# A change to a kernel

A Trainium2 kernel in raw Bass. Each change is traced through the code before it is run; then its result is given, and at the end why.

## The inputs

From the reference program:

~~~python
D_MODEL = 1024
BATCH = 1
SEQ = 512
DEPTH = 2
GRID_W = 64
CTX_LEN = 256
N_MOD = 9
FFN_DIM = 256 * ((8 * D_MODEL // 3 + 255) // 256)
SSD_P = 64
SSD_HEADS = D_MODEL // SSD_P
SSD_DI = SSD_HEADS * SSD_P
SSD_G = 2
SSD_N = 128
D_CONV = 5
CONV_CH = SSD_DI + 2 * SSD_G * SSD_N
CHUNK = 128
MLA_DN = 128
MLA_DR = 64
MLA_DV = 128
MLA_HEADS = D_MODEL // MLA_DV
MLA_Q_RANK = 3 * D_MODEL // 8
MLA_KV_RANK = D_MODEL // 4
GQA_HD = 64
GQA_HQ = D_MODEL // GQA_HD
GQA_HKV = GQA_HQ // 4
GQA_REP = GQA_HQ // GQA_HKV
WINDOW = 128
QBLK = 128
ROPE_BASE = 10000.0
EPS = 1e-6
N_EVEN = (DEPTH + 1) // 2
N_ODD = DEPTH // 2
_E0 = SSD_DI
_E1 = _E0 + CONV_CH
_E2 = _E1 + 2 * SSD_HEADS
_E3 = _E2 + MLA_Q_RANK
_E4 = _E3 + MLA_KV_RANK
E_SPLITS = [_E0, _E1, _E2, _E3, _E4]
E_IN = _E4 + MLA_DR
MIX_E = SSD_DI + MLA_HEADS * MLA_DV
O_SPLITS = [GQA_HQ * GQA_HD, GQA_HQ * GQA_HD + GQA_HKV * GQA_HD]
O_IN = GQA_HQ * GQA_HD + 2 * GQA_HKV * GQA_HD
F32 = jnp.float32
~~~

The reference program's inputs, by name, type and shape:

~~~text
x: float32 [1, 512, 1024]
c: float32 [1, 1024]
ctx: float32 [1, 256, 1024]
c_ctx: float32 [1024]
w_mod: float32 [2, 1024, 9216]
b_mod: float32 [2, 9216]
w_ff1_in: float32 [2, 1024, 5632]
w_ff1_out: float32 [2, 2816, 1024]
w_ff2_in: float32 [2, 1024, 5632]
w_ff2_out: float32 [2, 2816, 1024]
w_in_e: float32 [1, 1024, 3296]
conv_w: float32 [1, 5, 1536]
conv_b: float32 [1, 1536]
dt_bias: float32 [1, 2, 16]
a_log: float32 [1, 2, 16]
d_skip: float32 [1, 16]
ssd_norm: float32 [1, 1024]
mla_qa_norm: float32 [1, 384]
w_qb: float32 [1, 384, 1536]
mla_kv_norm: float32 [1, 256]
w_kvb: float32 [1, 256, 2048]
mla_qn_norm: float32 [1, 128]
mla_qr_norm: float32 [1, 64]
mla_kn_norm: float32 [1, 128]
mla_kr_norm: float32 [1, 64]
w_out_e: float32 [1, 2048, 1024]
w_in_o: float32 [1, 1024, 1536]
gqa_q_norm: float32 [1, 64]
gqa_k_norm: float32 [1, 64]
sink: float32 [1, 16]
w_out_o: float32 [1, 1024, 1024]
~~~

## The kernel

This version passes the check below. Parts that the changes do not touch are left out, as marked.

~~~python
from contextlib import ExitStack
import numpy as np
import concourse.bass as bass
from concourse import mybir
F32 = mybir.dt.float32
F32R = mybir.dt.float32r
ACT = mybir.ActivationFunctionType
ALU = mybir.AluOpType
AX = mybir.AxisListType.X
P = 128
D = 1024
DB = D // P
SEQ, CTX = 512, 256
T = SEQ + CTX
GRID_W = 64
LN_EXP = "natural_log_exp_and_others"
FFN = 2816
FB = FFN // P
EPS = 1e-6
NT = T // P
SEGS = ((0, SEQ, 0), (SEQ, T, 1))
Z0, XBC0, DT0, QA0, CKV0, KR0 = 0, 1024, 2560, 2592, 2976, 3232
HEADS, SP = 16, 64
MH, DN, DR, DV = 8, 128, 64, 128
QH, KVH, HD = 16, 4, 64
PART = (8, 8, 6)
RING = 4
SLOT = 8 * P
C_ID, C_ONE, C_BLK, C_UF, C_UB, C_TF, C_TB, C_MP, C_MN, C_SW, C_COS, C_SIN = (
    0, 128, 256, 384, 512, 640, 768, 896, 1024, 1152, 1280, 1792)
C_ALL = 2304
NEG = -1.0e30
VA_MOD, VA_C, VA_CC, VA_N = 0, 72, 80, 88
VB_MOD, VB_SSD, VB_QA, VB_KV, VB_QN, VB_KN, VB_QR, VB_KR, VB_GQ, VB_GK, VB_CB, VB_N = (
    0, 72, 80, 83, 85, 86, 87, 88, 89, 90, 91, 103)
VC_N = 60
# ... lines 37 to 87 left out
def build(nc, a, out):
# ... lines 89 to 91 left out
    with ExitStack() as ctx:
        def sb(name, cols):
            return ctx.enter_context(nc.sbuf_tensor(name, [P, cols], F32))
        def sem(name):
            return ctx.enter_context(nc.semaphore(name))
        ps = ctx.enter_context(nc.psum_tensor("ps", [P, 4096], F32))
        def pair(p, n=T):
            return ps[:, 1024 * p:1024 * p + n]
        HALF = T // 2
        def cuts(t):
            return [(c0, c0 + HALF) for c0 in (0, HALF)] if t == T else [(0, t)]
        def ps_at(p, c0, c1):
            b = c0 // HALF
            return ps[:, 1024 * p + 512 * b + c0 - HALF * b:1024 * p + 512 * b + c1 - HALF * b]
        def halves(p):
            return ps[:, 1024 * p:1024 * p + 1024].rearrange("p (b c) -> p b c", b=2)[:, :, 0:HALF]
        def two(x):
            return x.rearrange("p (b c) -> p b c", b=2)
        def bank(b, c0=0, c1=512):
            return ps[:, 512 * b + c0:512 * b + c1]
        h_sb = sb("h_sb", DB * T)
        arena = -(-nc.sbuf_base // 32) * 32
        def at(name, first, cols, dt=F32):
            return nc.alloc_sbuf_tensor_at(name, [P, cols], dt, offset=arena + 4 * first)
        u_sb = at("u_sb", 0, 8 * T)
# ... lines 117 to 121 left out
        m_sum = at("m_sum", 37 * T, 6 * D)
# ... lines 123 to 138 left out
        PADC = T + 8
# ... lines 140 to 147 left out
        WIN = 10 * P
# ... lines 149 to 162 left out
        def blocks_(x, t=T):
            return x[:, :].rearrange("p (b t) -> p b t", t=t)
# ... lines 165 to 176 left out
        def c_(at, n=P):
            return cst[:, at:at + n]
        ident, ones, blk64 = c_(C_ID), c_(C_ONE), c_(C_BLK)
        eps = small[:, 0:1]
        dtb, alog, aexp = small[0:32, 1:2], small[0:32, 2:3], small[0:32, 3:4]
        xin = u_sb[:, :].rearrange("p (n d) -> p n d", d=D)
        xtok = xin
        rows = rows[:, :].rearrange("p (n d) -> p n d", d=P)
        vt = vt[:, :].rearrange("p (n d) -> p n d", d=D)
        gv, btok = (x[:, :].rearrange("p (n d) -> p n d", d=256) for x in (gv, btok))
        btok_all, dtk_all = btok.rearrange("p n d -> p (n d)"), dtk[:, :]
        st = st[:, :].rearrange("p (d k n) -> p d k n", d=2, k=5)
        xdt = xdt[:, :].rearrange("p (b d n) -> p b d n", b=2, d=2)
        xw = xdt[:, 0, :, :]
        rr = rr[:, :].rearrange("p (b d n) -> p b d n", b=2, d=2)
        ee, mf = (x[:, :].rearrange("p (b n) -> p b n", b=2) for x in (ee, mf))
        gg = gg[:, :].rearrange("p (c d n) -> p c d n", c=NT, d=2)
        dtk = dtk[:, :].rearrange("p (k c h) -> p k c h", k=2, c=NT)
        dec = dec[:, :]
        wdt = wdt[:, :].rearrange("p (d c h) -> p d c h", d=2, c=NT)
        dcb = dec[:, 192:384].rearrange("p (c h) -> p c h", c=NT)
        kept = nc.dram_tensor("kept_u", (2, DB, P, T), F32R, kind="Internal").ap()
        const_in, x_in, rows_in = sem("const_in"), sem("x_in"), sem("rows_in")
        w_full = [sem(f"w_full{i}") for i in range(RING)]
        w_used = sem("w_used")
        eps_set = sem("eps_set")
        vec_t, vec_done, sc_done = sem("vec_t"), sem("vec_done"), sem("sc_done")
        xt_done, h_loaded = sem("xt_done"), sem("h_loaded")
        c_in = sem("c_in")
        m_full = [sem("m_full0"), sem("m_full1")]
        m_came = [sem(f"m_came{i}") for i in range(8)]
        m_used, m_mm, mod_raw, mod_done = sem("m_used"), sem("m_mm"), sem("mod_raw"), sem("mod_done")
        n_sq, n_ss, n_ln, n_rs, n_t, n_u = (sem("n_" + s) for s in ("sq", "ss", "ln", "rs", "t", "u"))
        n_lo, n_ac = sem("n_lo"), sem("n_ac")
        u_kept, u_back = sem("u_kept"), sem("u_back")
        hn_hi, hn_lo, at_oh, y_rnd, y_low = sem("hn_hi"), sem("hn_lo"), sem("at_oh"), sem("y_rnd"), sem("y_low")
        w_split_hi, w_split_lo = sem("w_split_hi"), sem("w_split_lo")
        f_silu, f_prod, f_hi, f_lo = sem("f_silu"), sem("f_prod"), sem("f_hi"), sem("f_lo")
        o_res = sem("o_res")
        hn_sq, hn_raw, hn_ss, hn_ln, hn_rs, hn_n, hn_rp, hn_sin, hn_cos, hn_fin = (
            sem("hn_" + s) for s in ("sq", "raw", "ss", "ln", "rs", "n", "rp", "sin", "cos", "fin"))
        v_mm, v_done = sem("v_mm"), sem("v_done")
        at_sc, at_m0, at_nm, at_ex, at_ri, at_pn, at_tr, at_pt, at_pv, at_o = (
            sem("at_" + s) for s in ("sc", "m0", "nm", "ex", "ri", "pn", "tr", "pt", "pv", "o"))
        kk_two, wn_tail = sem("kk_two"), sem("wn_tail")
        wn_sc, wn_mk, wn_mx, wn_m, wn_nm, wn_sk, wn_ex, wn_es, wn_l, wn_ri, wn_n0, wn_n1, wn_tr, wn_pt, wn_pv, wn_hi, wn_lo = (
            sem("wn_" + s) for s in ("sc", "mk", "mx", "m", "nm", "sk", "ex", "es", "l", "ri", "n0", "n1", "tr", "pt", "pv",
                                     "hi", "lo"))
        pj_ev = sem("pj_ev")
        cv_pad, cv_tap, cv_out, pad_zero = sem("cv_pad"), sem("cv_tap"), sem("cv_out"), sem("pad_zero")
        dt_abs, dt_exp, dt_ln, dt_dt, dt_da = (sem("dt_" + s) for s in ("abs", "exp", "ln", "dt", "da"))
        a_exp = sem("a_exp")
        tk_dt, tk_dtc, tk_x, tk_xc, tk_b, tk_bc = (sem("tk_" + s) for s in ("dt", "dtc", "x", "xc", "b", "bc"))
        dc_mm, dc_exp, dc_w = sem("dc_mm"), sem("dc_exp"), sem("dc_w")
        s_xw, s_mm, s_dec, s_st = sem("s_xw"), sem("s_mm"), sem("s_dec"), sem("s_st")
        g_mm, g_done = sem("g_mm"), sem("g_done")
        y_xdt, y_r, y_seg, y_sum, y_in, y_exp, y_e, y_m, y_t, y_s, y_x, y_mm, y_out = (
            sem("y_" + s) for s in ("xdt", "r", "seg", "sum", "in", "exp", "e", "m", "t", "s", "x", "mm", "out"))
        m_z, m_sq, m_ss, m_ln, m_rs, m_y = (sem("m_" + s) for s in ("z", "sq", "ss", "ln", "rs", "y"))
        out_t, out_c, out_st = sem("out_t"), sem("out_c"), sem("out_st")
        rk = lambda w: w.rearrange("(k p) n -> p k n", p=P)
        w_mod = [rk(a["w_mod"][l]) for l in range(2)]
# ... lines 239 to 243 left out
        def slot(s, k, m=P):
            return ring[:, s * SLOT:s * SLOT + k * m].rearrange("p (k m) -> p k m", m=m)
        class Filler:
            def __init__(self, sp):
                self.sp, self.n = sp, 0
            def put(self, parts, i=None, per=0, c=0):
# ... lines 250 to 253 left out
                else:
                    v = i * per + (self.n + c - RING + 1)
                    if not isinstance(v, int) or v > 0:
                        self.sp.wait_ge(w_used, v)
                for dst, src in parts(s):
                    self.sp.dma_start(dst, src).then_inc(w_full[s], 16)
                if i is None:
                    self.n += 1
        def landed(eng, n):
            eng.wait_ge(w_full[n % RING], 16 * LANDED[n])
        def block(w, k0, k, c0, m=P):
            return lambda s: [(slot(s, k, m), w[:, k0:k0 + k, bass.ds(c0, m)])]
        OUT = [(w_oute, 8, 8, T, 1, (o_hi, o_lo)), (w_oute, 0, 8, T, 1, (y_hi, y_lo)), (w_outo, 0, 8, SEQ, 4, (go_hi, go_lo))]
        FF_NORM = [0, 2, 3, 5]
        FF_T = [T, T, T, SEQ]
        PARTS = range(len(PART))
# ... lines 270 to 272 left out
        R_MLA, R_SSD, R_GQA = 0, 1, 2
        R_FF = lambda i_f, part: 3 + len(PART) * i_f + part
        RUN = ([R_FF(0, x) for x in PARTS] + [R_MLA, R_SSD] + [R_FF(1, x) for x in PARTS]
               + [R_FF(2, x) for x in PARTS] + [R_GQA] + [R_FF(3, x) for x in PARTS])
        RES = {r: DB * i for i, r in enumerate(RUN)}
        MODS = {(0, 0): [(0, 2), (1, 1), (1, 0)], (0, 1): [(1, 2), (2, 2)], (0, 2): [(2, 1), (2, 0)],
                (1, 0): [(3, 1), (3, 0), (3, 2)], (1, 1): [(4, 2)], (1, 2): [(4, 1), (4, 0)],
                (2, 0): [(5, 2)], (2, 2): [(5, 1), (5, 0)]}
        NORM_BY = {R_FF(0, 2): 1, R_SSD: 2, R_FF(1, 2): 3, R_FF(2, 2): 4, R_GQA: 5}
        MODS_AT = {1: (0, 2), 3: (1, 2), 4: (2, 2)}
        SEAM_BANK = {1: 4, 3: 2, 4: 4}
        JOBS = [(0, 1), (0, 0)] + [x for key in sorted(MODS) for x in MODS[key]]
        JOB = {x: i for i, x in enumerate(JOBS)}
        PIECES, n_first = {}, 16
        n_piece = n_first
        for key in sorted(MODS):
# ... lines 289 to 293 left out
        def sync_out(f, r):
            w, k0, nk = OUT[r][:3]
            with f.sp.Fori(1, DB // RING + 1) as i:
                for dd in range(-RING, 0):
                    f.put(block(w, k0, nk, i * (RING * P) + dd * P), i, RING, dd)
            f.n += DB
        BASE = {}
        n_ = 0
        def ff_names(i_f):
            return [x for part in PARTS for x in (("ffi", i_f, part), ("out", R_FF(i_f, part)))]
# ... lines 304 to 321 left out
        LANDED = []
        for i in range(n_):
            LANDED.append(transfers[i] + (LANDED[i - RING] if i >= RING else 0))
        FH = {(i_f, part): FB * i_f + sum(PART[:part]) for i_f in range(4) for part in PARTS}
        WIDE = [SLOT] * n_
# ... lines 327 to 333 left out
        def act_split(act, n):
            landed(act, n)
            if n > 1:
                act.wait_ge(w_used, n - 1)
            act.copy(w_hi[:, (n % 2) * SLOT:(n % 2) * SLOT + WIDE[n]],
                     ring[:, (n % RING) * SLOT:(n % RING) * SLOT + WIDE[n]]).then_inc(w_split_hi, 1)
        def act_split_in(act, i, c, base):
            n = base + c
            act.wait_ge(w_full[n % RING], i * 16 + 16 * LANDED[n])
            act.wait_ge(w_used, i * RING + (n - 1))
            act.copy(w_hi[:, (n % 2) * SLOT:(n % 2) * SLOT + SLOT],
                     ring[:, (n % RING) * SLOT:(n % RING) * SLOT + SLOT]).then_inc(w_split_hi, 1)
        def dve_split(dve, n, i=0):
            if isinstance(i, int):
                n, i = n + RING * i, 0
            dve.wait_ge(w_split_hi, i * RING + (n + 1))
            b, s = (n % 2) * SLOT, (n % RING) * SLOT
            dve.tensor_tensor(w_lo[:, b:b + WIDE[n]], ring[:, s:s + WIDE[n]], w_hi[:, b:b + WIDE[n]],
                              ALU.subtract).then_inc(w_split_lo, 1)
        def three_products(pe, p, n, k, hi, lo, t, start, stop, whole=False):
            wh, wl = (w[:, (n % 2) * SLOT + P * k:(n % 2) * SLOT + P * k + P] for w in (w_hi, w_lo))
            halved = t == T and not whole
            cs = cuts(t) if halved else [(c0, min(t, c0 + 512)) for c0 in range(0, t, 512)]
            for i, (w, x) in enumerate(((wh, hi), (wh, lo), (wl, hi))):
                for c0, c1 in cs:
                    mm = pe.matmul(ps_at(p, c0, c1) if halved else pair(p)[:, c0:c1], w, x[:, c0:c1],
                                   start=start and i == 0, stop=stop and i == 2)
            return mm
        def read_as(p, x, t):
            return (two(x), halves(p)) if t == T else (x, pair(p, t))
        def mod_group(g):
            return mod[:, 48 * g:48 * g + 48].rearrange("p (q d s) -> p q d s", q=3, d=8)
        def bmod(g):
            v = va if g < 3 else vb
            return v[:, g % 3 * 24:g % 3 * 24 + 24].rearrange("p (q d) -> p q d", q=3)
        NORM_T = [T, T, T, T, T, SEQ]
        NORM_RUN = range(6)
        NEXT = [("ffi", 0, 0), "even", ("ffi", 1, 0), ("ffi", 2, 0), "odd", ("ffi", 3, 0)]
        NORM_AFTER = [None, R_FF(0, 2), R_SSD, R_FF(1, 2), R_FF(2, 2), R_GQA]
        def h_ready(eng, n, d):
            if n == 0:
                eng.wait_ge(h_loaded, d + 1)
            else:
                eng.wait_ge(o_res, RES[NORM_AFTER[n]] + d + 1)
        def act_square(act, n, d):
# ... lines 379 to 383 left out
            else:
                first = 6 * (n - 1)
                if d < 2:
                    act.wait_ge(n_ss, 7 + n)
                    if first:
                        act.wait_ge(n_ac, first)
                else:
                    act.wait_ge(n_ac, first + max(1, d - 2))
            act.activation(sqn[:, d % 2, :t], h[:, d, :t], ACT.Square).then_inc(n_sq, 1)
        def pool_squares(pool, n):
            t = NORM_T[n]
            for d in range(1, DB - 1):
                pool.wait_ge(n_sq, 8 * n + d + 1)
                if d > 1:
                    pool.wait_ge(n_ac, 6 * (n - 1) + d - 1)
                pool.tensor_tensor(acc[:, :t], sqn[:, 0, :t] if d == 1 else acc[:, :t], sqn[:, d % 2, :t],
                                   ALU.add).then_inc(n_ac, 1)
        def act_norm(act, n):
            t = NORM_T[n]
# ... lines 403 to 419 left out
        def act_shift(act, n, run, d):
            t = NORM_T[n]
            act.wait_ge(n_t, 8 * run + d + 1)
            for t0, t1, s in SEGS:
                if t0 < t:
                    x = act.activation(u_hi[:, d, t0:t1], hid_f[:, d % 2, t0:t1], ACT.Identity,
                                       bias=mod_group(n)[:, 0, d, s:s + 1])
            x.then_inc(n_u, 1)
# ... lines 428 to 448 left out
        def dve_norm(dve, n):
# ... lines 450 to 453 left out
            dve.wait_ge(n_rs, n + 1)
            dve.wait_ge(mod_done, max(JOB[n, 0], JOB[n, 1]) + 1)
            for q in range(DB + 1):
                if q < DB:
# ... lines 458 to 461 left out
                if q == 6 and n in MODS_AT:
                    for slot_, job in enumerate(MODS[MODS_AT[n]]):
                        dve_mod(dve, job, slot_, SEAM_BANK[n])
        def dve_scale(dve, n, run, d):
            t = NORM_T[n]
            if d >= 2:
                dve.wait_ge(n_lo, 8 * run + d - 1)
            for t0, t1, s in SEGS:
                if t0 < t:
                    x = dve.scalar_tensor_tensor(out=hid_f[:, d % 2, t0:t1], in0=h[:, d, t0:t1],
                                                 scalar=mod_group(n)[:, 1, d, s:s + 1],
                                                 in1=rsn[:, t0:t1], op0=ALU.mult, op1=ALU.mult)
            x.then_inc(n_t, 1)
        def dve_low(dve, n, run, d):
            t = NORM_T[n]
            dve.wait_ge(n_u, 8 * run + d + 1)
            for t0, t1, s in SEGS:
                if t0 < t:
                    x = dve.scalar_tensor_tensor(out=u_lo[:, d, t0:t1], in0=hid_f[:, d % 2, t0:t1],
                                                 scalar=mod_group(n)[:, 0, d, s:s + 1],
                                                 in1=u_hi[:, d, t0:t1], op0=ALU.add, op1=ALU.subtract)
            x.then_inc(n_lo, 1)
        def mod_src(x, k):
            g, q = x
            return w_mod[g // 3][:, k, (g % 3 * 3 + q) * D:(g % 3 * 3 + q + 1) * D]
        def pool_mod_first(pool):
            for n in range(n_first):
                if n >= 8:
                    pool.wait_ge(m_used, n - 7)
                pool.dma_start(m_first[:, D * (n % 8):D * (n % 8) + D],
                               mod_src(JOBS[n // DB], n % DB)).then_inc(m_came[n % 8], 16)
        def pool_keep(pool):
            for d in range(DB):
                pool.wait_ge(n_lo, 8 * NORM_RUN[1] + d + 1)
                for e, x in enumerate((u_hi, u_lo)):
                    pool.dma_start(kept[e, d], x[:, d, :]).then_inc(u_kept, 16)
        def pool_fetch(pool):
            pool.wait_ge(u_kept, 32 * DB)
            pool.wait_ge(at_o, n_mla)
            for d in range(DB):
                for e, x in enumerate((u_hi, u_lo)):
                    pool.dma_start(x[:, d, :], kept[e, d]).then_inc(u_back, 16)
        def pool_mod(pool, i_f, part):
            if part == 0:
                pool.wait_ge(n_t, 8 * (NORM_RUN[FF_NORM[i_f]] + 1))
            for n, x, k, _ in PIECES[i_f, part]:
                if n >= n_first + 2:
                    pool.wait_ge(m_used, n - 1)
                pool.dma_start(m_in[:, D * (n % 2):D * (n % 2) + D], mod_src(x, k)).then_inc(m_full[n % 2], 16)
        def m_add(dve, w, k, slot_):
            for s in range(2):
                at_, by = m_sum[:, D * (2 * slot_ + s):D * (2 * slot_ + s) + D], sc[:, 2 * k + s:2 * k + s + 1]
                if k:
                    x = dve.scalar_tensor_tensor(out=at_, in0=w, scalar=by, in1=at_, op0=ALU.mult, op1=ALU.add)
                else:
                    x = dve.tensor_scalar(at_, w, by, None, ALU.mult)
            x.then_inc(m_used, 1)
        def dve_mod_first(dve, job):
            for k in range(DB):
                n = DB * job + k
                if n == 0:
                    dve.wait_ge(sc_done, 1)
                if k:
                    dve.wait_ge(m_used, n)
                dve.wait_ge(m_came[n % 8], 16 * (n // 8 + 1))
                m_add(dve, m_first[:, D * (n % 8):D * (n % 8) + D], k, job)
        def dve_mod_piece(dve, n, x, k, slot_, first, jobs):
            if k:
                dve.wait_ge(m_used, n - jobs + 1)
            elif first:
                dve.wait_ge(m_mm, first)
            dve.wait_ge(m_full[n % 2], 16 * ((n - n_first) // 2 + 1))
            m_add(dve, m_in[:, D * (n % 2):D * (n % 2) + D], k, slot_)
        def pe_mod(pe, x, slot_, used, first=4):
            pe.wait_ge(m_used, used)
            q = x[1]
            for d in range(DB):
                for s in range(2):
                    c0 = 16 * q + 2 * d + s
                    mm = pe.matmul(bank(first + slot_, c0, c0 + 1), m_sum[:, D * (2 * slot_ + s) + P * d:D * (2 * slot_ + s) + P * d + P],
                                   ones[:, 0:1], start=True, stop=True)
            mm.then_inc(m_mm, 1)
        def dve_mod(dve, x, slot_, first=4):
            g, q = x
            dve.wait_ge(m_mm, JOB[x] + 1)
            raw = bank(first + slot_, 16 * q, 16 * q + 16).rearrange("p (d s) -> p d s", s=2)
            m = mod_group(g)
            for s in range(2):
                y = dve.scalar_tensor_tensor(out=m[:, q, :, s], in0=raw[:, :, s],
                                             scalar=1.0 if q == 1 else 0.0, in1=bmod(g)[:, q, :],
                                             op0=ALU.add, op1=ALU.add)
            y.then_inc(mod_raw, 1)
            dve.wait_ge(mod_raw, JOB[x] + 1)
            dve.tensor_scalar(m[:, q, :, :], m[:, q, :, :], 0.5 if q == 2 and g % 3 != 1 else 1.0, None,
                              ALU.mult).then_inc(mod_done, 1)
        def sync_ffi(f, i_f, part):
            def body(i):
                for jj in range(2):
                    for up in range(2):
                        col = up * FFN + (sum(PART[:part]) + jj) * P
                        f.put(block(w_ffi[i_f], 0, 8, i * (2 * P) + col), i, 4, 2 * jj + up)
            body(0)
            with f.sp.Fori(1, PART[part] // 2) as i:
                body(i)
            f.n += 2 * PART[part]
        def pe_ffi(pe, i_f, part):
            t, b, m = FF_T[i_f], FH[i_f, part], BASE["ffi", i_f, part]
            if part:
                pe.wait_ge(o_res, RES[R_FF(i_f, part - 1)] + DB - 1)
            def body(i):
                for jj in range(2):
                    if isinstance(i, int) and jj == 0 and part == 0:
                        for k in range(DB + 1):
                            for up in range(2):
                                kk = k - up
                                if k == 0 and up == 0 or k == 1 and up == 1:
                                    v = b - 1
                                    if v > 0:
                                        pe.wait_ge((f_silu, f_prod)[up], v)
# ... lines 581 to 588 left out
                        continue
                    if isinstance(i, int) and jj == 1 and part == 0 and FF_NORM[i_f] in MODS_AT:
                        pe.wait_ge(mod_raw, JOB[MODS[MODS_AT[FF_NORM[i_f]]][-1]] + 1)
                    if part and isinstance(i, int) and jj == 1:
                        pe.wait_ge(o_res, RES[R_FF(i_f, part - 1)] + DB)
                    for up, sem_ in ((0, f_silu), (1, f_prod)):
                        v = b + jj - 1
                        if not isinstance(i, int):
                            pe.wait_ge(sem_, i * 2 + v)
                        elif v > 0:
# ... lines 599 to 607 left out
        def act_ffi(act, i_f, part):
            t, n, b = FF_T[i_f], BASE["ffi", i_f, part], FH[i_f, part]
            def body(i):
                for jj in range(2):
                    for up in range(2):
                        c = 2 * jj + up
                        if not part and isinstance(i, int) and not i and c < 3:
                            continue
                        if isinstance(i, int):
                            act_split(act, n + c)
                        else:
                            act_split_in(act, i, c, n)
                    if not isinstance(i, int) or jj:
                        round_hidden(act, i * 2 + (jj - 1), 1 - jj, i * 2 + (b + jj), t)
                    if not part and isinstance(i, int) and not i and not jj:
# ... lines 623 to 636 left out
        def round_hidden(act, j, q, done, t):
            act.wait_ge(f_prod, done)
            dst = hid_hi[:, j:j + 1, :t] if isinstance(j, int) else hid_hi[:, bass.ds(j, 1), :t]
            act.copy(dst, hid_f[:, q:q + 1, :t]).then_inc(f_hi, 1)
        def mods_used(i_f, part):
            return PIECES[i_f, part][-1][0] + 1
        def dve_prod(dve, q, t):
            if t == T:
                return dve.tensor_tensor(two(hid_f[:, q, :]), two(hid_f[:, q, :]), halves(2 + q), ALU.mult)
            return dve.tensor_tensor(hid_f[:, q, :t], hid_f[:, q, :t], pair(2 + q, t), ALU.mult)
        def dve_ffi(dve, i_f, part):
            pieces = PIECES.get((i_f, part))
            t, n, b = FF_T[i_f], BASE["ffi", i_f, part], FH[i_f, part]
            rounds = PART[part]
            def mods(i, jj, spot):
                if pieces is None:
                    return
                late = 0 if part else 3
                spots, u = 3 * rounds - late, (2 * i + jj) * 3 + spot - late
                jobs = len(MODS[i_f, part])
                for piece in pieces[u * len(pieces) // spots:(u + 1) * len(pieces) // spots] if u >= 0 else []:
                    dve_mod_piece(dve, *piece, JOB[MODS[i_f, part][0]], jobs)
            def body(i):
                for jj in range(2):
# ... lines 661 to 671 left out
                    if part or not isinstance(i, int) or i or jj:
                        dve_split(dve, n + 2 * jj + 1, i)
                    mods(i, jj, 1)
                    if not isinstance(j, int) or j >= 0:
                        dve.wait_ge(f_hi, i * 2 + (b + jj))
                        d = (lambda x: x[:, j:j + 1, :t] if isinstance(j, int) else x[:, bass.ds(j, 1), :t])
                        dve.tensor_tensor(d(hid_lo), hid_f[:, q:q + 1, :t], d(hid_hi), ALU.subtract).then_inc(f_lo, 1)
                    mods(i, jj, 2)
            if pieces is not None:
                for i in range(PART[part] // 2):
                    body(i)
# ... lines 683 to 686 left out
        def act_out(act, r):
            w, k0, nk, t, g, src = OUT[r]
            n = NORM_BY.get(r)
            if n:
                act.preload_act_table_set(LN_EXP)
            for d in range(2 if r < 3 else 0, DB):
                act_split(act, BASE["out", r] + d)
                if r >= 3 and d == 1:
                    round_hidden(act, nk - 1, (nk - 1) % 2, FH[src] + nk, t)
                if n and d >= 2:
                    act_square(act, n, d - 2)
        def dve_out_ff(dve, r):
# ... lines 699 to 701 left out
            for x in range(DB if last else DB + 2):
# ... lines 703 to 708 left out
                if x == 1:
                    dve.wait_ge(f_hi, FH[i_f, part] + nk)
                    dve.tensor_tensor(hid_lo[:, nk - 1, :t], hid_f[:, q, :t], hid_hi[:, nk - 1, :t],
                                      ALU.subtract).then_inc(f_lo, 1)
                jobs = [] if last else MODS.get((i_f, part), [])
                if jobs and x == 2:
                    dve_mod(dve, jobs[0], 0)
                    dve.wait_ge(mod_done, JOB[jobs[0]] + 1)
                if x == DB + 1 and part + 1 < len(PART):
                    dve_split(dve, BASE["ffi", i_f, part + 1])
                if x >= 2:
                    dve_residual(dve, r, x - 2)
                if x == 6:
                    for slot_, job in enumerate(jobs):
                        if slot_:
                            dve_mod(dve, job, slot_)
        def pe_out(pe, r):
            w, k0, nk, t, g, src = OUT[r]
            ff = r >= 3
            if ff:
                pe.wait_ge(f_lo, FH[src] + nk - 1)
            mods = MODS.get(src, []) if ff and r not in NORM_BY else []
            hi, lo = (hid_hi, hid_lo) if ff else src
            for d in range(DB):
                if RES[r] + d > 1:
                    pe.wait_ge(o_res, RES[r] + d - 1)
                n = BASE["out", r] + d
                pe.wait_ge(w_split_lo, n + 1)
                for k in range(nk):
                    if ff and d == 0 and k == nk - 1:
                        pe.wait_ge(f_lo, FH[src] + nk)
                    if r == R_SSD and d == 0:
                        pe.wait_ge(y_low, k + 1)
                    mm = three_products(pe, d % 2, n, k, hi[:, k], lo[:, k], t, k == 0, k == nk - 1)
                mm.then_inc(w_used, 1)
                if d < len(mods):
                    pe_mod(pe, mods[d], d, mods_used(*src))
        def dve_residual(dve, r, d):
            t, g = OUT[r][3:5]
            dve.wait_ge(w_used, BASE["out", r] + d + 1)
            whole = t < T
            for t0, t1, s in SEGS if whole else ((0, HALF, 0), (HALF, SEQ, 0), (SEQ, T, 1)):
                if t0 < t:
                    x = dve.scalar_tensor_tensor(out=h[:, d, t0:t1],
                                                 in0=pair(d % 2)[:, t0:t1] if whole else ps_at(d % 2, t0, t1),
                                                 scalar=mod_group(g)[:, 2, d, s:s + 1],
                                                 in1=h[:, d, t0:t1], op0=ALU.mult, op1=ALU.add)
            x.then_inc(o_res, 1)
        def dve_out(dve, r):
            b = BASE["out", r]
            for d in range(DB):
                if d + 2 < DB:
                    dve_split(dve, b + d + 2)
                dve_residual(dve, r, d)
        GAIN = {"qn": VB_QN, "kn": VB_KN, "qr": VB_QR, "kr": VB_KR, "gq": VB_GQ, "gk": VB_GK}
        WIDTH = {"qa": 384, "ckv": 256, "kr": 64, "qn": 128, "kn": 128, "qr": 64, "gk": 64, "gq": 64}
        DST = {"qa": qa, "ckv": ckv, "qn": qn, "kn": kn, "qr": qr, "gk": gk, "gq": gq}
        def dst_of(it):
            if it["kind"] == "gk":
                return gk[:, 2 * it["i"], :]
            return kr if it["kind"] == "kr" else DST[it["kind"]][:, it["i"], :]
        def gain_of(it):
            k = {"qa": VB_QA + it["i"], "ckv": VB_KV + it["i"]}.get(it["kind"], GAIN.get(it["kind"]))
            return vb[:, k:k + 1]
        def item_chunk(it):
            kind, i = it["kind"], it["i"]
            if kind == "qa":
# ... lines 776 to 791 left out
        def item_in(it):
            return {"qn": (3, qa_hi, qa_lo), "qr": (3, qa_hi, qa_lo),
                    "kn": (2, ckv_hi, ckv_lo)}.get(it["kind"], (8, u_hi, u_lo))
        def sync_items(f, m0, m1):
            for m in range(m0, m1):
                f.put(item_chunk(items[m]))
        def pe_items(pe, m0, m1, norm_n):
            base = BASE["even" if m0 == 0 else "odd"]
            for q in range(m0, m1 + 2):
# ... lines 801 to 826 left out
                if m0 <= m < m1:
                    it = items[m]
                    pe.wait_ge(hn_sq, m + 1)
                    if m == m0:
                        pe.wait_ge(mod_raw, JOB[MODS[MODS_AT[norm_n]][-1]] + 1)
                    if it["start"] and it["norm"] > 0:
                        pe.wait_ge(hn_ln, it["norm"])
# ... lines 834 to 839 left out
                if m0 <= m < m1 and items[m]["rope"]:
                    it = items[m]
                    pe.wait_ge(hn_n, it["norm"] + 1)
                    if it["nrope"] > 0:
                        pe.wait_ge(hn_sin, it["nrope"])
                    pe.matmul(bank(6), c_(C_SW), dst_of(it)[:, 0:SEQ], start=True, stop=True).then_inc(hn_rp, 1)
        def act_items(act, m0, m1, base):
            act.preload_act_table_set(LN_EXP)
            for q in range(m0, m1 + 1):
                if q < m1:
# ... lines 850 to 855 left out
                    dst, src = read_as(q % 2, sqh[:, q % 2, :t], t)
                    act.activation(dst, src, ACT.Square).then_inc(hn_sq, 1)
                    if it["kind"] == "kn" and it["i"] == 0:
                        act.wait_ge(u_kept, 32 * DB)
                    dst, src = read_as(q % 2, dst_of(it)[:, :t], t)
                    act.activation(dst, src, ACT.Identity, scale=gain_of(it)).then_inc(hn_raw, 1)
                m = q - 1
                if m0 <= m and items[m]["stop"]:
# ... lines 864 to 878 left out
        def dve_items(dve, m0, m1):
            base = BASE["even" if m0 == 0 else "odd"]
            for m in range(m0, m1 + 1):
                if m < m1:
                    dve_split(dve, base + m - m0 + 2)
                    if items[m]["stop"]:
                        dve_head_norm(dve, m)
                if m > m0 and items[m - 1]["rope"]:
                    dve_rope(dve, items[m - 1])
# ... lines 888 to 902 left out
        def dve_rope(dve, it):
            nr = it["nrope"]
            d, tmp = dst_of(it)[:, 0:SEQ], rope_t[:, :]
            dve.wait_ge(hn_rp, nr + 1)
            if nr:
                dve.wait_ge(hn_fin, nr)
            dve.tensor_tensor(tmp, cst[:, C_SIN:C_SIN + SEQ], bank(6), ALU.mult).then_inc(hn_sin, 1)
            dve.tensor_tensor(d, d, cst[:, C_COS:C_COS + SEQ], ALU.mult).then_inc(hn_cos, 1)
            dve.wait_ge(hn_sin, nr + 1)
            dve.wait_ge(hn_cos, nr + 1)
            dve.tensor_tensor(d, d, tmp, ALU.add).then_inc(hn_fin, 1)
        def sync_v(f, which):
            for half in range(2):
                if which == "e":
                    src = w_kvb.rearrange("p k (h n) -> p k h n", n=DN + DV)[:, :, 4 * half:4 * half + 4, DN:DN + DV]
                    f.put(lambda s, src=src: [(slot(s, 2, 512)[:, k, :].rearrange("p (h n) -> p h n", n=DV),
                                               src[:, k]) for k in range(2)])
                else:
                    f.put(block(w_ino, 4 * half, 4, (QH + KVH) * HD, 256))
        def v_products(pe, out, xh, xl, n, k, m, start, stop):
            b = (n % 2) * SLOT + m * k
            for i, (x, w) in enumerate(((xh, w_hi), (xl, w_hi), (xh, w_lo))):
                mm = pe.matmul(out, x, w[:, b:b + m], start=start and i == 0, stop=stop and i == 2)
            return mm
# ... lines 927 to 955 left out
        def dve_v_e(dve):
            dve.wait_ge(u_kept, 32 * DB)
            for half in range(2):
                for i in range(NT):
                    if i < NT - 1:
                        dve.wait_ge(v_mm, 5 * half + i + 1)
                    else:
                        dve.wait_ge(w_used, BASE["v_e"] + half + 1)
                    dve.tensor_copy(vt[:, i, 512 * half:512 * half + 512], bank((half * NT + i) % 4)).then_inc(v_done, 1)
                dve_split(dve, BASE["out", R_MLA] + half)
        def dve_v_o(dve):
            for i in range(NT):
                if i < NT - 1:
                    dve.wait_ge(v_mm, 10 + i + 1)
                else:
                    dve.wait_ge(w_used, BASE["v_o"] + 2)
                dve.tensor_copy(gv[:, i, :], bank(i, 0, 256)).then_inc(v_done, 1)
# ... lines 973 to 1071 left out
        WU = []
# ... lines 1073 to 1084 left out
        NWU = len(WU)
# ... lines 1086 to 1091 left out
        def win(u, c0, c1):
            return ps[:, 1536 * (u % 2) + c0:1536 * (u % 2) + c1]
        def pool_keys(pool):
            for b in range(2):
                pool.wait_ge(hn_fin, items[n_even + b]["nrope"] + 1)
                pool.wait_ge(hn_n, items[n_even + b]["norm"] + 1)
                for e in range(2):
                    pool.tensor_copy(gk[64 * e:64 * e + 64, 2 * b + 1, :], gk[64:128, 2 * b, :]).then_inc(kk_two, 1)
                pool.wait_ge(kk_two, 3 * b + 2)
                pool.tensor_copy(gk[64:128, 2 * b, :], gk[0:64, 2 * b, :]).then_inc(kk_two, 1)
# ... lines 1102 to 1180 left out
        def dve_window(dve):
            for u in range(NWU + 3):
                if u < NWU:
# ... lines 1184 to 1188 left out
                    dve.tensor_tensor(s, c_(mk, w).rearrange("p (o n) -> p o n", o=1).broadcast_to([P, 2, w]), s,
                                      ALU.add).then_inc(wn_mk, 1)
                    dve.wait_ge(wn_mk, u + 1)
                    c = x["first"][1]
# ... lines 1193 to 1202 left out
                if 0 <= i < NWU:
                    f, n = gst[:, i % 4], WU[i]["n"]
                    dve.wait_ge(wn_ex, 2 * i + 2)
                    dve.wait_ge(wn_es, i + 1)
                    dve.tensor_tensor(f[:, 4, :], f[:, 4, :], f[:, 5, :], ALU.add).then_inc(wn_l, 1)
                    dve.wait_ge(wn_l, i + 1)
                    dve.reciprocal(f[:, 6, :], f[:, 4, :]).then_inc(wn_ri, 1)
# ... lines 1210 to 1218 left out
        PJ = [("dt", 0)] + [("c", i) for i in range(12)] + [("z", i) for i in range(8)]
        def sync_proj(f):
            f.put(block(w_ine, 0, 8, DT0))
            for i in range(12):
                f.put(block(w_ine, 0, 8, XBC0 + P * i))
            for i in range(8):
                f.put(block(w_ine, 0, 8, Z0 + P * i))
# ... lines 1226 to 1272 left out
        def dve_proj(dve):
# ... lines 1274 to 1283 left out
            for i in range(len(PJ) - 2):
                dve_split(dve, b + i + 2)
                if i == 12:
                    dve.wait_ge(dt_ln, 1)
                    dve.scalar_tensor_tensor(out=dtw[:, 3, :], in0=dtw[:, 0, :], scalar=0.0, in1=dtw[:, 2, :],
                                             op0=ALU.max, op1=ALU.add).then_inc(dt_dt, 1)
                    dve.wait_ge(dt_dt, 1)
                    dve.wait_ge(a_exp, 1)
# ... lines 1292 to 1299 left out
                for tap in range(5):
                    w = vc[:, 12 * tap + i:12 * tap + i + 1]
                    if tap:
                        dve.wait_ge(cv_tap, 5 * i + tap)
                        dve.scalar_tensor_tensor(out=y, in0=pad[:, i % 2, tap:tap + n], scalar=w, in1=y,
                                                 op0=ALU.mult, op1=ALU.add).then_inc(cv_tap, 1)
                    else:
                        dve.tensor_scalar(y, pad[:, i % 2, 0:n], w, None, ALU.mult).then_inc(cv_tap, 1)
        ORDER = ((4, 5, 0, 1, 2, 3), (5, 4, 3, 2, 1, 0))
# ... lines 1309 to 1345 left out
        def pe_decay(pe):
            pe.wait_ge(tk_dtc, 1)
            pe.wait_ge(pj_ev, len(PJ))
            pe.matmul(bank(0, 0, 96), c_(C_UF), dtk[:, 1, :, 0:16], start=True, stop=True)
            pe.matmul(bank(0, 96, 192), c_(C_UB), dtk[:, 1, :, 16:32], start=True, stop=True)
            pe.matmul(bank(0, 192, 384), ones, dtk[:, 1, :, :], start=True, stop=True).then_inc(dc_mm, 1)
        def act_decay(act):
            act.wait_ge(dc_mm, 1)
            act.activation(dec[:, 0:384], bank(0, 0, 384), ACT.Exp).then_inc(dc_exp, 1)
        STEPS = [(g, dr_, k) for g in range(2) for k in range(5) for dr_ in range(2)]
        def head_bc(v, n):
            return v.rearrange("p (h o) -> p h o", o=1).broadcast_to([P, v.shape[-1], n])
# ... lines 1358 to 1371 left out
        def pe_states(pe, g):
            for q in range(10 * g, 10 * g + 10):
# ... lines 1374 to 1382 left out
                pe.matmul(bank(6 + q % 2), btok[:, c, P * g:P * g + P], xw[:, q % 2, :],
                          start=True, stop=True).then_inc(s_mm, 1)
        def dve_states(dve, g):
            ndec = 8 * g
            for q in range(10 * g, 10 * g + 10):
# ... lines 1388 to 1401 left out
                dve.wait_ge(s_mm, q + 1)
                dve.tensor_tensor(s, s, bank(6 + q % 2), ALU.add).then_inc(s_st, 1)
        def pe_gram(pe, g):
            for c in range(NT):
                q = NT * g + c
                if q % NT >= 2:
                    pe.wait_ge(g_done, 2 * (q - 1))
                elif g == 1:
                    pe.wait_ge(s_st, 20)
                else:
                    pe.wait_ge(s_st, 10)
                t0 = P * c
                pe.matmul(bank(6 + c % 2, 0, P), bc[:, g, t0:t0 + P], bc[:, 2 + g, t0:t0 + P],
                          start=True, stop=True).then_inc(g_mm, 1)
        def dve_gram(dve, g):
            for c in range(NT):
                dve.wait_ge(g_mm, NT * g + c + 1)
                for dr_, tri in ((0, C_TF), (1, C_TB)):
                    dve.tensor_tensor(gg[:, c, dr_, :], c_(tri), bank(6 + c % 2, 0, P), ALU.mult).then_inc(g_done, 1)
        YU = [(g, c, hf) for g in range(2) for c in range(NT) for hf in range(2)]
# ... lines 1422 to 1442 left out
        def directions(c):
            return [dr_ for dr_ in range(2) if ORDER[dr_].index(c)]
        def both_to(v):
            return sum(len(directions(x[1])) == 2 for x in YU[:v + 1])
        def wait_skip(eng, v):
            if len(directions(YU[v][1])) == 2:
                eng.wait_ge(y_x, both_to(v))
            else:
                eng.wait_ge(y_s, v + 1)
        def y_bank(v, n, c0=0, c1=512):
            return bank(4 * (v % 2) + n, c0, c1)
        def pe_y(pe, g):
            for v in range(12 * g, 12 * g + 13):
                if v < 12 * g + 12:
# ... lines 1457 to 1463 left out
                    pe.matmul(y_bank(v, 0), c_(C_UF), rr[:, v % 2, 0, :], start=True, stop=False)
                    pe.matmul(y_bank(v, 0), c_(C_UB), rr[:, v % 2, 1, :], start=False, stop=True).then_inc(y_seg, 1)
                    if v >= 2:
                        pe.wait_ge(y_e, v - 1)
# ... lines 1468 to 1501 left out
        def act_y(act, g):
            for v in range(12 * g, 12 * g + 12):
                _, c, hf = YU[v]
                act.wait_ge(y_seg, v + 1)
                act.activation(y_bank(v, 0), y_bank(v, 0), ACT.Exp).then_inc(y_exp, 1)
                act.wait_ge(y_sum, v + 1)
                if v >= 2:
                    act.wait_ge(y_t, v - 1)
                c0, c1 = 256 * directions(c)[0], 256 * directions(c)[-1] + 256
                act.activation(ee[:, v % 2, 512 + c0:512 + c1], y_bank(v, 1, c0, c1), ACT.Exp).then_inc(y_e, 1)
        def dve_y(dve, g):
            for v in range(12 * g, 12 * g + 13):
# ... lines 1514 to 1527 left out
                if w >= 12 * g:
# ... lines 1529 to 1531 left out
                    if len(directions(cw)) == 2:
                        dve.wait_ge(y_s, w + 1)
                        dve.tensor_tensor(y, y, y_bank(w, 2, 256, 512).rearrange("p (b t) -> p b t", b=2),
                                          ALU.add).then_inc(y_x, 1)
                if v < 12 * g + 12:
                    c0, c1 = 256 * directions(c)[0], 256 * directions(c)[-1] + 256
# ... lines 1538 to 1541 left out
                if w >= 12 * g:
                    dve.wait_ge(y_mm, w + 1)
                    wait_skip(dve, w)
                    dve.tensor_tensor(y, y, y_bank(w, 3, 0, 256).rearrange("p (b t) -> p b t", b=2), ALU.add).then_inc(y_out, 1)
                if v < 12 * g + 12:
                    dve.wait_ge(y_t, v + 1)
# ... lines 1548 to 1553 left out
        def pool_merge(pool):
            pool.wait_ge(y_out, 24)
            for b in range(8):
                pool.tensor_tensor(xs[:, b, :], xs[:, b, :], z[:, b, :], ALU.mult).then_inc(m_z, 1)
# ... lines 1558 to 1576 left out
        def pe_merge(pe):
            pe.wait_ge(y_out, 24)
            for b in range(8):
                pe.wait_ge(m_sq, b + 1)
                for c0, c1 in ((0, 512), (512, T)):
                    mm = pe.matmul(pair(2 + b // 4)[:, c0:c1], ones, sqn[:, b % 2, c0:c1], start=b % 4 == 0, stop=b % 4 == 3)
                mm.then_inc(m_ss, 1)
# ... lines 1584 to 1596 left out
        def sync_ff(f, i_f):
            for part in PARTS:
                sync_ffi(f, i_f, part)
                sync_out(f, R_FF(i_f, part))
        def pe_ff(pe, i_f):
            for part in PARTS:
                pe_ffi(pe, i_f, part)
                pe_out(pe, R_FF(i_f, part))
        def act_ff(act, i_f):
            for part in PARTS:
                act_ffi(act, i_f, part)
                act_out(act, R_FF(i_f, part))
        def dve_ff(dve, i_f):
            for part in PARTS:
                dve_ffi(dve, i_f, part)
                dve_out_ff(dve, R_FF(i_f, part))
        def act_mla_out(act):
            b = BASE["out", R_MLA]
            for d in range(DB):
                act_split(act, b + d + 2)
        def dve_mla_out(dve):
            b = BASE["out", R_MLA]
            for d in range(DB):
                if d < DB - 1:
                    dve_split(dve, b + d + 2)
                dve_residual(dve, R_MLA, d)
            dve_split(dve, b + DB + 1)
        block_ = ctx.enter_context(nc.Block())
        @block_.sync
        def _(sp):
            f = Filler(sp)
            for i, src in enumerate((a["c"][0], a["c_ctx"])):
                sp.dma_start(ct[:, 8 * i:8 * i + 8], src.rearrange("(k p) -> p k", p=P),
                             allow_slow_non_contiguous=True).then_inc(c_in, 16)
            sp.dma_start(cst[:, :], a["shape_constants"]).then_inc(const_in, 16)
            for n in range(NT):
                src = a["x"][0, P * n:P * n + P, :] if n < 4 else a["ctx"][0, P * (n - 4):P * (n - 3), :]
                sp.dma_start(xin[:, n, :], src).then_inc(x_in, 16)
            flat = lambda x: x.rearrange("l (n p) -> l n p", p=P)
            for dst, src in [
# ... lines 1637 to 1660 left out
            ]:
                sp.dma_start(dst, src, allow_slow_non_contiguous=True).then_inc(rows_in, 16)
            sync_ff(f, 0)
            assert f.n == BASE["even"]
# ... lines 1665 to 1838 left out
INPUTS = ["x", "c", "ctx", "c_ctx", "w_mod", "b_mod", "w_ff1_in", "w_ff1_out", "w_ff2_in", "w_ff2_out",
# ... lines 1840 to 1842 left out
def kernel(**inputs):
# ... lines 1844 to 1850 left out
    for name, v in arrays.items():
        sent[f"in_{name}"] = v
        aps[name] = nc.dram_tensor(f"in_{name}", v.shape, mybir.dt.from_np(v.dtype), kind="ExternalInput").ap()
    out = nc.dram_tensor("out_h", (SEQ, D), F32, kind="ExternalOutput").ap()
# ... lines 1855 to 1858 left out
~~~

## The check

Each version is built for the chip and then run in the instruction-level simulator with its race detector on. The run must end, and the outputs must be finite and agree with the reference within bounds. A version can fail by a data race, a semaphore race, a deadlock, NaN or inf, wrong values, a read of memory that it has not written, or a refusal by the build. The simulator fills memory that was never written with NaN and refuses most reads of bytes that still belong to an earlier tile.

## Change 1, to the kernel above

~~~diff
--- before.py
+++ after.py
@@ -205,7 +205,7 @@
         c_in = sem("c_in")
         m_full = [sem("m_full0"), sem("m_full1")]
         m_came = [sem(f"m_came{i}") for i in range(8)]
-        m_used, m_mm, mod_raw, mod_done = sem("m_used"), sem("m_mm"), sem("mod_raw"), sem("mod_done")
+        m_used, m_fold, m_mm, mod_raw, mod_done = sem("m_used"), sem("m_fold"), sem("m_mm"), sem("mod_raw"), sem("mod_done")
         n_sq, n_ss, n_ln, n_rs, n_t, n_u = (sem("n_" + s) for s in ("sq", "ss", "ln", "rs", "t", "u"))
         n_lo, n_ac = sem("n_lo"), sem("n_ac")
         u_kept, u_back = sem("u_kept"), sem("u_back")
@@ -532,6 +532,25 @@
                 dve.wait_ge(m_mm, first)
             dve.wait_ge(m_full[n % 2], 16 * ((n - n_first) // 2 + 1))
             m_add(dve, m_in[:, D * (n % 2):D * (n % 2) + D], k, slot_)
+            if k == DB - 1 and x in HALVED:
+                dve.wait_ge(m_used, n + 1)
+                dve_fold(dve, x, slot_)
+        HALVED = [x for key in sorted(MODS) if key not in MODS_AT.values() for x in MODS[key]]
+        def dve_fold(dve, x, slot_):
+            c, e = D * 2 * slot_, D * 2 * slot_ + D
+            n = HALVED.index(x) + 1
+            dve.tensor_tensor(m_sum[0:64, c:c + D], m_sum[0:64, c:c + D], m_sum[64:128, c:c + D], ALU.add)
+            dve.tensor_tensor(m_sum[64:128, e:e + D], m_sum[0:64, e:e + D], m_sum[64:128, e:e + D],
+                              ALU.add).then_inc(m_fold, 1)
+        def pe_mod_halves(pe, x, slot_):
+            pe.wait_ge(m_fold, HALVED.index(x) + 1)
+            for d in range(DB):
+                c0 = 16 * x[1] + 2 * d
+                c, e = D * 2 * slot_ + P * d, D * (2 * slot_ + 1) + P * d
+                pe.matmul(bank(4 + slot_, c0, c0 + 1), m_sum[0:64, c:c + P], ones[0:64, 0:1], start=True, stop=True)
+                mm = pe.matmul(bank(7, 64 * slot_ + c0, 64 * slot_ + c0 + 1), m_sum[64:128, e:e + P], ones[64:128, 0:1],
+                               start=True, stop=True)
+            mm.then_inc(m_mm, 1)
         def pe_mod(pe, x, slot_, used, first=4):
             pe.wait_ge(m_used, used)
             q = x[1]
@@ -543,11 +562,14 @@
             mm.then_inc(m_mm, 1)
         def dve_mod(dve, x, slot_, first=4):
             g, q = x
+            other = first == 4 and x in HALVED
             dve.wait_ge(m_mm, JOB[x] + 1)
             raw = bank(first + slot_, 16 * q, 16 * q + 16).rearrange("p (d s) -> p d s", s=2)
             m = mod_group(g)
             for s in range(2):
-                y = dve.scalar_tensor_tensor(out=m[:, q, :, s], in0=raw[:, :, s],
+                y = dve.scalar_tensor_tensor(out=m[:, q, :, s], in0=raw[:, :, s] if not other or not s else
+                                             bank(7, 64 * slot_ + 16 * q, 64 * slot_ + 16 * q + 16).rearrange(
+                                                 "p (d s) -> p d s", s=2)[:, :, 0],
                                              scalar=1.0 if q == 1 else 0.0, in1=bmod(g)[:, q, :],
                                              op0=ALU.add, op1=ALU.add)
             y.then_inc(mod_raw, 1)
@@ -742,7 +764,7 @@
                     mm = three_products(pe, d % 2, n, k, hi[:, k], lo[:, k], t, k == 0, k == nk - 1)
                 mm.then_inc(w_used, 1)
                 if d < len(mods):
-                    pe_mod(pe, mods[d], d, mods_used(*src))
+                    pe_mod_halves(pe, mods[d], d)
         def dve_residual(dve, r, d):
             t, g = OUT[r][3:5]
             dve.wait_ge(w_used, BASE["out", r] + d + 1)
~~~

### Trace

1. The hunks in order.
   - Semaphores: `m_fold` is added beside `m_used` and `m_mm`.
   - `dve_mod_piece`: after the k = 7 `m_add` of a job in `HALVED`, it waits `m_used` n + 1 and calls `dve_fold`.
   - `HALVED`: the jobs of every `MODS` key outside `MODS_AT.values()`.
   - `dve_fold`: two Vector `tensor_tensor` adds inside `m_sum`, over 64 partitions each, with `m_fold` raised on the second.
   - `pe_mod_halves`: waits on `m_fold`, then issues 16 matmuls with K = 64, into bank 4 + slot_ and bank 7, and raises `m_mm`.
   - `dve_mod`: for s = 1 of a halved job, it reads bank 7 at column 64·slot_ + 16q.
   - `pe_out`: calls `pe_mod_halves` in place of `pe_mod`.

2. Which jobs are in `HALVED`? The values of `MODS_AT` are (0,2), (1,2) and (2,2). The sorted remainder gives (0,0): 3 jobs; (0,1): 2; (1,0): 3; (1,1): 1; (2,0): 1. That is ten. `pe_out` sets `mods` only where `r not in NORM_BY`. `NORM_BY` holds `R_FF(0,2)`, `R_FF(1,2)` and `R_FF(2,2)`, so the keys with pieces that remain are the same five. The first two jobs, (0,1) and (0,0), are in no `MODS` entry, so `other` is false for them. Each halved job has one fold and one consumer, provided the pieces come in slot order. Part of `PIECES` is left out. The wait `n - jobs + 1` for k > 0 fits slots interleaved under each k.

3. Does the fold see finished sums? At k = 7 the last `m_add` raises `m_used` once for piece n, on its second instruction. `dve.wait_ge(m_used, n + 1)` follows. The Vector queue is strict FIFO according to the Trainium skill's TensorE page, and the increment rides on the second of the two adds. For slot 0, c = 0 and e = 1024; for slot 2, c = 4096 and e = 5120, ending at 6144 = 6·D. Both stay inside `m_sum`. The second fold add reads only the e columns, so it does not depend on the first. Its own output overwrites its in1 at the same addresses, element for element. These bounds and waits close.

4. Are the fold's operands legal for the Vector engine? The first add is `m_sum[0:64, c:c + D], m_sum[0:64, c:c + D], m_sum[64:128, c:c + D]`. The output starts at partition 0, in0 at 0 and in1 at 64. Both inputs are SBUF tensors: `m_sum = at("m_sum", 37 * T, 6 * D)` comes from `alloc_sbuf_tensor_at`. The second has in0 at partition 0, in1 at 64 and output at 64. The Trainium skill's VectorE page, on two Vector instructions with no wait between them, says that the compiler back end compares the start partitions of the SBUF inputs of `tensor_tensor`, among others, and refuses with NCC_IBIR297 when they differ. Here 0 differs from 64 in both instructions. Neither input is in PSUM, and the instruction is `tensor_tensor` itself, so no exemption stated there applies. The check builds each version for the chip, so this refusal precedes any run.

5. The same section describes a hang. The first fold is an instruction with two SBUF inputs in quadrants 0 and 2. The second reads its in1 through the second read interface, from quadrant 2 again, with no wait between them. Its output starts in quadrant 2 while the last SBUF output started in quadrant 0, so `held` is true for it and the pair is not exposed. The hang is not established; the refusal does not depend on it.

6. Are the new matmuls sound? For d = 0, slot 0: lhsT is `m_sum[0:64, 0:128]` and rhs is `ones[0:64, 0:1]`, the same start partition for both. The output is [128, 1] in bank 4, column 16q. The other pair starts at 64 on both operands and writes bank 7. Two row tiles therefore write two different banks, which avoids the row-tile collision. Each matmul has `start=True, stop=True`, so cleared bits in neighbouring columns lose no data. After the fold, rows 0:64 of c hold the s = 0 partial sums and rows 64:128 of e hold s = 1. A sum over 64 rows gives the full total, so the values close.

7. Is bank 7 free? During `pe_out` the products use `d % 2`, so banks 0 to 3. Bank 7 is the upper half of pair 3, read by `dve_prod` at q = 1. `pe_out` waits `f_lo` at `FH[src] + nk` before finishing d = 0. That count follows the last product through `round_hidden`, so the product reads are done. The next `pe_ffi` with part > 0 waits `o_res` at `RES + DB - 1`, 7 residuals. `dve_out_ff` runs its last mods at x = 6, after residual 4, so those reads come first. This side closes.

8. Is bank 7 shared safely between slots? Take key (0,0), three jobs. PE runs d = 0, slot 0 mods, d = 1, then slot 1 mods, which write bank 5 and bank 7. The Vector engine at x = 2 runs `dve_mod(dve, jobs[0], 0)`, which now reads bank 7 columns 16q onward. Its wait is `m_mm` at `JOB + 1`, met by slot 0. PE's slot 1 waits only on `m_fold`, already raised during `ffi`. For this key RES[r] is 0, so `if RES[r] + d > 1` gives no `o_res` wait at d = 1; at d = 2 the wait asks for residual 0 of this run, too late for slot 1. Nothing printed puts the slot 0 read before the slot 1 write. Before the change these were banks 4 and 5. By the PSUM page, a TensorE write and a VectorE read in one bank and quadrant collide even at disjoint columns.

9. Does timing hide it? The d = 1 products stand between the two on PE, so an overlap is possible rather than certain. Slot 2 is better placed: its write follows d = 2, which waits residual 0, issued after the slot 0 read. Residual 3 at x = 5 waits for d = 3, which PE finishes after the slot 2 mods, so the slot 1 read at x = 6 is after them.

10. Weighing. Two faults stand. The fold's mismatched input partitions are certain on every schedule and are met at build time. The unordered bank 7 access between slots 0 and 1 would be next, as a PSUM bank conflict, if the build let the fold through. The forecast is a refusal by the build at the first `dve_fold` add, with a bank conflict as the alternative.

Verdict before the run: the build refuses it (chance of passing: 7 in 100).

### Result

The version failed with a data race.

~~~text
PsumBankConflict: PSUM bank conflict (core 0): PE WRITE(ps) and the earlier DVE READ(ps) both use PSUM bank 7, partitions 0-31, and nothing orders them: the earlier instruction is DVE instruction #162 and engine PE is only synchronized with DVE instructions through #159.
Prior Instruction I-20258 : DVE TensorScalarPtr out=[dt.float32@mod_set+33:[[288, 128], [2, 8]]] in=[dt.float32@ps_set+3616:[[4096, 128], [2, 8]], 0, dt.float32@va_set+16:[[88, 128], [1, 8]]] op0=AluOpType.add reverse0=False op1=AluOpType.add reverse1=False apply_transpose=False is_tensor_scalar_addr=False is_scalar_tensor_tensor=True is_tensor_tensor_scan=False negate_second_output=False  update:S[mod_raw]++1
Current Instruction I-2194 :  PE Matmult out=[dt.float32@ps_set+3664:[[4096, 128], [1, 1]]] in=[dt.float32@cst_set+147584:[[2304, 64], [1, 1]], dt.float32@m_sum_57_set+396288:[[6144, 64], [1, 128]]] start_tensor_calc=True stop_tensor_calc=True tile_size=(64, 128) tile_position=(64, 0) 
~~~

## Trying a fix

Step 8 found this. The DVE READ at 3616 is bank 7, column 32: slot 0, q = 2, s = 1. The PE WRITE at 3664 is column 80: slot 1, q = 1. PE is ordered only through #159, while the read is #162.

~~~diff
--- before.py
+++ after.py
@@ -545,4 +545,6 @@
         def pe_mod_halves(pe, x, slot_):
             pe.wait_ge(m_fold, HALVED.index(x) + 1)
+            if slot_ == 1:
+                pe.wait_ge(mod_raw, JOB[x])
             for d in range(DB):
                 c0 = 16 * x[1] + 2 * d
~~~

For slot 1, JOB[x] counts the slot 0 job, whose mod_raw increment rides on the bank 7 read. That read needs only slot 0's m_mm, so no cycle arises. Slot 2 already follows residual 0; making it wait for the slot 1 read at x = 6 would deadlock through residual 3. The next ffi is gated by seven residuals. The left-out split lines and a later fault at the folds or values remain the risks, both judged small. Chance of passing: 86 in 100.

The patched version passed the check.

The pass confirms that waiting for slot 0's `mod_raw` orders the bank 7 pair, and that the wait closes no cycle. It does not settle the two-quadrant fold; the patched version was not run on a chip. The patch cures the fault and gives up only the overlap of slot 1's matmuls with the Vector work up to and including slot 0's read; the d = 2 products already waited for residual 0, which follows that read. "Needs only slot 0's m_mm" is too narrow: Vector first passes `dve.wait_ge(f_hi, FH[i_f, part] + nk)` at x = 1. PE's `f_lo` wait in d = 0 already requires the instruction after that wait, so it adds no cycle.

## Why change 1 failed

The deciding rule, in the Trainium skill's PSUM page and the message, is that two engines on one bank and quadrant need an order even at disjoint columns. Before the change `bank(first + slot_, ...)` gave each slot its own bank, so slot 1's write could not meet slot 0's read. On a chip an overlap raises `PSUM_COLLISION` and can corrupt the read. Whether the times would meet was not run.

The trace in hindsight. Step 8 found the exact pair; steps 4 and 10 lost the forecast by ranking it second. Step 4 took the NCC_IBIR297 rule for `tensor_tensor` inputs at different start partitions as a refusal made by this check's build. The version reached the simulator, and the patched version passes with `dve_fold` unchanged, so this check does not enforce that rule. The page says that the compiler back end refuses such an instruction. That disagreement stands.

The printed code could not show which refusals the check makes, but it did show the race with no such assumption: `pe.wait_ge(m_fold, HALVED.index(x) + 1)` against a `dve_mod` at `x == 2`.

Step 9's "possible rather than certain" concerned timing on a chip. The checker reported missing order, so the overlap did not have to be shown. Step 5 stopped at the two folds and did not follow the second, itself a two-quadrant instruction, to its successor. The printed candidates in `dve_ffi` write SBUF from partition 0 after an output at 64, so by the same model they are held.

To carry over. When a change gathers results of several jobs into one PSUM bank at different columns, check that each TensorE write is ordered against every Vector read of another job there, because the rule goes by bank and quadrant. Either order serves: slot 1's write is put after slot 0's read, while slot 2's write comes before slot 1's read.
